# A change to a kernel

A Trainium2 kernel in Tile for eight cores. Each change is traced through the code before it is run; then its result is given, and at the end why.

## The inputs

From the reference program:

~~~python
D_MODEL = 1024
BATCH = 1
SEQ = 512
DEPTH = 2
GRID_W = 64
CTX_LEN = 256
N_MIXERS = 2
N_MLA = (DEPTH + 1) // 2
N_HYENA = DEPTH // 2
MLA_HEADS = 16
QK_NOPE = 64
QK_ROPE = 32
QK_DIM = QK_NOPE + QK_ROPE
V_HEAD = 64
Q_LORA = 512
KV_LORA = 256
ROPE_THETA = 10000.0
Q_BLOCK = 128
HY_BANDS = 16
HY_POS_DIM = 1 + 2 * HY_BANDS
HY_FILTER_HIDDEN = 64
HY_DECAY_SLOW = math.log(100.0) / 1.5
HY_DECAY_FAST = math.log(100.0) / 0.3
HY_FILTER_INIT = 0.02
D_FF = 2816
EPS = 1e-6
F32 = jnp.float32
kernel_name = 'hybrid_mla_hyena_prefix_dit'
~~~

The reference program's inputs, by name, type and shape, before any split over the cores:

~~~text
x: bfloat16 [1, 512, 1024]
c: bfloat16 [1, 1024]
ctx: bfloat16 [1, 256, 1024]
c_ctx: bfloat16 [1024]
mod_w: bfloat16 [2, 1024, 6144]
mod_b: bfloat16 [2, 6144]
norm_mix_g: bfloat16 [2, 1024]
norm_ffn_g: bfloat16 [2, 1024]
mla_w_dq: bfloat16 [1, 1024, 512]
mla_g_q: bfloat16 [1, 512]
mla_w_uq: bfloat16 [1, 512, 1536]
mla_w_dkv: bfloat16 [1, 1024, 288]
mla_g_kv: bfloat16 [1, 256]
mla_w_uk: bfloat16 [1, 256, 1024]
mla_w_uv: bfloat16 [1, 256, 1024]
mla_w_o: bfloat16 [1, 1024, 1024]
hy_w_in: bfloat16 [1, 1024, 3072]
hy_b_in: bfloat16 [1, 3072]
hy_conv_w: bfloat16 [1, 3, 3072]
hy_conv_b: bfloat16 [1, 3072]
hy_f_w1: bfloat16 [1, 33, 64]
hy_f_b1: bfloat16 [1, 64]
hy_f_freq1: bfloat16 [1, 64]
hy_f_w2: bfloat16 [1, 64, 64]
hy_f_b2: bfloat16 [1, 64]
hy_f_freq2: bfloat16 [1, 64]
hy_f_w3: bfloat16 [1, 64, 2048]
hy_decay: bfloat16 [1, 1024]
hy_d_bias: bfloat16 [1, 1024]
hy_w_out: bfloat16 [1, 1024, 1024]
hy_b_out: bfloat16 [1, 1024]
ffn_w_up: bfloat16 [2, 1024, 5632]
ffn_conv_w: bfloat16 [2, 3, 5632]
ffn_conv_b: bfloat16 [2, 5632]
ffn_w_down: bfloat16 [2, 2816, 1024]
final_g: bfloat16 [1024]
~~~

## The kernel

This version passes the check below. Parts that the changes do not touch are left out, as marked.

~~~python
import math
import ml_dtypes
import numpy as np
import concourse.bass as bass
from concourse import mybir
BF = mybir.dt.bfloat16
HF = mybir.dt.float16
F32 = mybir.dt.float32
I32 = mybir.dt.int32
ACT = mybir.ActivationFunctionType
ALU = mybir.AluOpType
AX = mybir.AxisListType
GROUP = [list(range(8))]
RANKS = ("core_a", "core_b", "hbm")
L = 512
FF = 352
EPS = 1e-6
SCALE = 1.0 / math.sqrt(96.0)
def input_shard_spec():
    return {
        "x": (None, RANKS, None),
        "ctx": (None, RANKS, None),
        "c": (None, RANKS),
        "c_ctx": (RANKS,),
        "mod_w": (None, RANKS, None),
        "mla_w_uq": (None, None, RANKS),
        "mla_w_uk": (None, None, RANKS),
        "mla_w_uv": (None, None, RANKS),
        "ffn_w_down": (None, RANKS, None),
        "hy_d_bias": (None, RANKS),
        "hy_decay": (None, RANKS),
    }
def _bf(a):
    return np.ascontiguousarray(np.asarray(a, dtype=np.float32).astype(ml_dtypes.bfloat16))
def _f32(a):
    return np.ascontiguousarray(np.asarray(a, dtype=np.float32))
def _rope_table(copies, scale=1.0):
    rows = L // 64
    row = np.repeat(np.arange(rows, dtype=np.float32), 64)
    col = np.tile(np.arange(64, dtype=np.float32), rows)
    half = 16
    inv = (10000.0 ** (-np.arange(0, half, 2, dtype=np.float32) / half)).astype(np.float32)
    ar, ac = row[:, None] * inv, col[:, None] * inv
    ang = np.concatenate([ar, ar, ac, ac], axis=-1)
    sign = np.where(np.arange(32) % 16 < 8, -1.0, 1.0)[:, None]
    cs = [np.cos(ang).T * scale] * copies + [np.sin(ang).T * sign * scale] * copies
    return _f32(np.concatenate(cs, axis=0))
def _pos_features():
    t = np.linspace(0.0, 1.0, L, dtype=np.float32)
    w = (2.0 * math.pi * np.arange(L, dtype=np.float32) / L).astype(np.float32)
    f = np.linspace(1e-4, 15, 16, dtype=np.float32)
    z = np.concatenate([t[:, None], np.cos(w[:, None] * f), -np.sin(w[:, None] * f)], axis=-1)
    return t, _f32(z.T)
def kernel(tc, ins, outs):
    nc = tc.nc
    pid = nc.partition_id()
    V, S, T, G, D = nc.vector, nc.scalar, nc.tensor, nc.gpsimd, nc.sync
    out = outs[0]
    n = np.arange(L, dtype=np.float64)
    ang = 2.0 * np.pi / 1024.0 * np.outer(n, n + 0.5)
    cs_lk = nc.inline_tensor(_bf(np.stack([np.cos(ang), np.sin(ang)])), name="cs_lk")
    cs_kl = nc.inline_tensor(_bf(np.stack([np.cos(ang).T, np.sin(ang).T]) / 32.0), name="cs_kl")
    rope_d = nc.inline_tensor(_rope_table(1), name="rope_d")
    ropeq_d = nc.inline_tensor(_rope_table(2, SCALE), name="ropeq_d")
    tvec, zfeat = _pos_features()
    zhi = _bf(zfeat)
    zf_d = nc.inline_tensor(np.concatenate([zhi, _bf(zfeat - zhi.astype(np.float32))], axis=0), name="zf_d")
    tv_d = nc.inline_tensor(_f32(-tvec.reshape(4, 128).T), name="tv_d")
    id_d = nc.inline_tensor(_bf(np.eye(128)), name="id_d")
    import contextlib
    with contextlib.ExitStack() as st:
        wp = st.enter_context(tc.sbuf_pool(name="wp", bufs=1))
        wk = st.enter_context(tc.sbuf_pool(name="wk", bufs=1))
        ps1 = tc.psum_pool(name="ps1", bufs=1)
        cur = {"p": ps1.__enter__(), "b": 3}
        ET = mybir.EngineType
        st.enter_context(tc.manual_schedule(engines={ET.PE, ET.Activation, ET.DVE, ET.Pool}))
        def sb(shape, dt, name, tag=None, bufs=None, pool=None):
            return (pool or wk).tile(list(shape), dt, name=name, tag=tag or name, bufs=bufs)
        def pt(shape, name, dt=F32, tag="b", bufs=None):
            bufs = bufs or cur["b"]
            return cur["p"].tile(list(shape), dt, name=name, tag=tag, bufs=bufs)
        def gate(load, after):
            tc.add_manual_dep(load.ins, after.ins.name,
                              mybir.DependencyInfo(mybir.DependencyClass.Sync, mybir.DependencyReason.DATA),
                              reason="load phase")
        cT = sb([128, 2], BF, "cT", pool=wp)
        modw = ins["mod_w"]
        mwa = sb([128, 2048], BF, "mwa", pool=wp)
        ident = sb([128, 128], BF, "ident", pool=wp)
        xc = sb([96, 1024], BF, "xc", pool=wp)
        D.dma_start(out=cT[:, 0:1], in_=ins["c"][0].rearrange("(p k) -> p k", k=1))
        S.dma_start(out=xc[0:64, :], in_=ins["x"][0])
        D.dma_start(out=cT[:, 1:2], in_=ins["c_ctx"][:].rearrange("(p k) -> p k", k=1))
        G.dma_start(out=ident[:], in_=id_d[:])
        D.dma_start(out=mwa[:, 0:1024], in_=modw[0, :, 0:1024])
        S.dma_start(out=xc[64:96, :], in_=ins["ctx"][0])
        D.dma_start(out=mwa[:, 1024:2048], in_=modw[0, :, 1024:2048])
        epst = sb([128, 1], F32, "epst")
        V.memset(epst[:], EPS)
        warm = sb([1, 2], F32, "warm")
        S.preload_act_table_set("natural_log_exp_and_others")
        rows2 = sb([118, 128], BF, "rows2", pool=wp)
        G.dma_start(out=rows2[0:96, :], in_=ins["mod_b"][:, :].rearrange("d (m p) -> (d m) p", p=128))
        G.dma_start(out=rows2[96:112, :], in_=ins["norm_mix_g"][:, :].rearrange("d (m p) -> (d m) p", p=128))
        G.dma_start(out=rows2[112:116, :], in_=ins["mla_g_q"][0].rearrange("(m p) -> m p", p=128))
        G.dma_start(out=rows2[116:118, :], in_=ins["mla_g_kv"][0].rearrange("(m p) -> m p", p=128))
        identh = sb([128, 128], HF, "identh", pool=wp)
        rows4 = sb([32, 128], BF, "rows4", pool=wp)
        wdkv = sb([128, 8, 288], BF, "wdkv", pool=wp)
        wdq = sb([128, 8, 512], BF, "wdq", pool=wp)
        rope = sb([128, L], F32, "rope", pool=wp)
        ropek = sb([128, 64], F32, "ropek", pool=wp)
        wuk = sb([128, 2, 128], BF, "wuk", pool=wp)
        wuv = sb([128, 2, 128], BF, "wuv", pool=wp)
        wuq = sb([128, 4, 192], BF, "wuq", pool=wp)
        mwb = sb([128, 4096], BF, "mwb", pool=wp)
        def loads_dkv(after, k):
            ld = D.dma_start(out=wdkv[:, k:k + 4, :], in_=ins["mla_w_dkv"][0].rearrange("(k p) n -> p k n", p=128)[:, k:k + 4, :])
            if after is not None:
                gate(ld, after)
        def loads_latent(after):
            def ld(o, i, q=D):
                gate(q.dma_start(out=o, in_=i), after)
            ld(wdq[:, 0:4, :], ins["mla_w_dq"][0].rearrange("(k p) n -> p k n", p=128)[:, 0:4, :])
            ld(wdq[:, 4:8, :], ins["mla_w_dq"][0].rearrange("(k p) n -> p k n", p=128)[:, 4:8, :])
            ld(ropek[64:128, :], rope_d[:, bass.ds(pid * 64, 64)])
            ld(wuk[:], ins["mla_w_uk"][0].rearrange("(k p) n -> p k n", p=128))
            ld(wuq[:], ins["mla_w_uq"][0].rearrange("(k p) n -> p k n", p=128))
            ld(wuv[:], ins["mla_w_uv"][0].rearrange("(k p) n -> p k n", p=128))
        def loads_q(after):
            gate(D.dma_start(out=rope[:], in_=ropeq_d[:]), after)
        def loads_mwb(after, hh):
                gate(D.dma_start(out=mwb[:, 2048 * hh:2048 * hh + 2048], in_=modw[0, :, 2048 + 2048 * hh:4096 + 2048 * hh]), after)
        wo = sb([128, 8, 1024], BF, "wo", pool=wp)
        rows1 = sb([64, 128], BF, "rows1", pool=wp)
        V.memset(rows1[:], 0.0)
        wup = [sb([128, 8, 2 * FF], BF, f"wup{l}", pool=wp) for l in range(2)]
        wdn = [sb([128, 3, 1024], BF, f"wdn{l}", pool=wp) for l in range(2)]
        tv = sb([128, 4], F32, "tv", pool=wp)
        decb = sb([128, 128], BF, "decb", pool=wp)
        win = sb([128, 8, 3, 128], BF, "win", pool=wp)
        wout = sb([128, 8, 1024], BF, "wout", pool=wp)
        fw1b = sb([66, 64], BF, "fw1b", pool=wp)
        fcol = sb([64, 4], BF, "fcol", pool=wp)
        zf = sb([66, L], BF, "zf", pool=wp)
        fw2b = sb([64, 64], BF, "fw2b", pool=wp)
        fw3b = sb([64, 2, 128], BF, "fw3b", pool=wp)
        def load_ffn(l, after, hh):
                src = ins["ffn_w_up"][l].rearrange("(k p) n -> p k n", p=128)
                for ag in range(2):
                    gate(D.dma_start(out=wup[l][:, 4 * hh:4 * hh + 4, FF * ag:FF * ag + FF],
                                     in_=src[:, 4 * hh:4 * hh + 4, bass.ds(pid * FF + 2816 * ag, FF)]), after)
        def load_down(l, after):
            gate(D.dma_start(out=wdn[l][:, 0:2, :], in_=ins["ffn_w_down"][l, 0:256].rearrange("(k p) n -> p k n", p=128)), after)
            gate(D.dma_start(out=wdn[l][0:96, 2, :], in_=ins["ffn_w_down"][l, 256:352]), after)
        def loads_attention(after):
            def ld(o, i):
                gate(D.dma_start(out=o, in_=i), after)
            big, small = [], []
            late["small"] = small
            for hh in range(4):
                big.append((wo[:, 2 * hh:2 * hh + 2, :],
                            ins["mla_w_o"][0].rearrange("(k p) n -> p k n", p=128)[:, 2 * hh:2 * hh + 2, :]))
            cw, cb = ins["ffn_conv_w"], ins["ffn_conv_b"]
            for ag in range(2):
                base = pid * FF + ag * 2816
                small.append((rows1[12 * ag:12 * ag + 12, :], cw.rearrange("l t n -> (l t) n")[:, bass.ds(base, 256)].rearrange("t (j p) -> t j p", p=128)))
                small.append((rows1[24 + 6 * ag:30 + 6 * ag, 0:96], cw[:, :, bass.ds(base + 256, 96)]))
                small.append((rows1[36 + 4 * ag:40 + 4 * ag, :], cb[:, bass.ds(base, 256)].rearrange("l (j p) -> l j p", p=128)))
                small.append((rows1[44 + 2 * ag:46 + 2 * ag, 0:96], cb[:, bass.ds(base + 256, 96)]))
            small.append((rows1[48:57, :], ins["hy_conv_w"][0].rearrange("t (g c) -> t g c", g=3)[:, :, bass.ds(pid * 128, 128)]))
            small.append((rows1[57:60, :], ins["hy_b_in"][0].rearrange("(g c) -> g c", g=3)[:, bass.ds(pid * 128, 128)]))
            small.append((rows1[60:63, :], ins["hy_conv_b"][0].rearrange("(g c) -> g c", g=3)[:, bass.ds(pid * 128, 128)]))
            small.append((rows1[63:64, :], ins["hy_d_bias"][:, :]))
            small.extend(pool_loads[11:])
            for i, b in enumerate(big):
                ld(*b)
                for c in small[2 * i:2 * i + 2]:
                    ld(*c)
        def loads_pool():
            small = []
            small.append((rows4[0:16, :], ins["norm_ffn_g"][:, :].rearrange("d (m p) -> (d m) p", p=128)))
            small.append((rows4[16:24, :], ins["final_g"][:].rearrange("(m p) -> m p", p=128)))
            small.append((rows4[24:32, :], ins["hy_b_out"][0].rearrange("(m p) -> m p", p=128)))
            for o, i in ((fcol[:, 0:1], "hy_f_b1"), (fcol[:, 1:2], "hy_f_freq1"), (fcol[:, 2:3], "hy_f_b2"), (fcol[:, 3:4], "hy_f_freq2")):
                small.append((o, ins[i][0].rearrange("(p k) -> p k", k=1)))
            small.append((decb[:], ins["hy_decay"][0:1, :].to_broadcast([128, 128])))
            small.append((tv[:], tv_d[:]))
            small.append((zf[:], zf_d[:]))
            small.append((fw1b[0:33, :], ins["hy_f_w1"][0]))
            small.append((fw1b[33:66, :], ins["hy_f_w1"][0]))
            small.append((fw2b[:], ins["hy_f_w2"][0]))
            small.append((fw3b[:], ins["hy_f_w3"][0].rearrange("h (a n) -> h a n", a=2)[:, :, bass.ds(pid * 128, 128)]))
            return small
        def loads_mod1(after):
            mw1 = sb([128, 6144], BF, "mw1", pool=wp, tag="mwb")
            for hh in range(4):
                gate(D.dma_start(out=mw1[:, 1536 * hh:1536 * hh + 1536], in_=modw[1, :, 1536 * hh:1536 * hh + 1536]), after)
            late.update(mw1=mw1)
            small = late["small"]
            for i in range(3):
                load_up0(i, after)
                for o, i_ in (small[8 + 2 * i:10 + 2 * i] if i < 2 else small[12:]):
                    gate(D.dma_start(out=o, in_=i_), after)
        def load_up0(i, after):
            src = ins["ffn_w_up"][0].rearrange("(k p) n -> p k n", p=128)
            hh, ag = i // 2, i % 2
            gate(D.dma_start(out=wup[0][:, 4 * hh:4 * hh + 4, FF * ag:FF * ag + FF],
                             in_=src[:, 4 * hh:4 * hh + 4, bass.ds(pid * FF + 2816 * ag, FF)]), after)
        def loads_tlk(after):
            def ld(o, i):
                gate(D.dma_start(out=o, in_=i), after)
            tlk = [sb([128, 4, L], BF, f"tlk{i}", pool=wp, tag=("mwa", "wdkv")[i]) for i in range(2)]
            for i in range(2):
                ld(tlk[i][:], cs_lk[i].rearrange("(k p) n -> p k n", p=128))
            late.update(tlk=tlk)
        late = {}
        def loads_hyena_in(after):
            def ld(o, i):
                gate(D.dma_start(out=o, in_=i), after)
            ld(wdn[0][:, 0:2, :], ins["ffn_w_down"][0, 0:256].rearrange("(k p) n -> p k n", p=128))
            ld(wdn[0][0:96, 2, :], ins["ffn_w_down"][0, 256:352])
            loads_tlk(after)
            for g in range(3):
                ld(win[:, :, g, :], ins["hy_w_in"][0].rearrange("(k p) n -> p k n", p=128)[:, :, bass.ds(pid * 128 + 1024 * g, 128)])
            load_wout(1, after)
        def loads_tkl(i, after):
            def ld(o, i):
                gate(D.dma_start(out=o, in_=i), after)
            if "tkl" not in late:
                late["tkl"] = sb([128, 2, 4, L], BF, "tkl", pool=wp, tag="wdq")
            ld(late["tkl"][:, i], cs_kl[i].rearrange("(k p) n -> p k n", p=128))
        def load_wout(hh, after):
            gate(D.dma_start(out=wout[:, 2 * hh:2 * hh + 2, :],
                             in_=ins["hy_w_out"][0].rearrange("(k p) n -> p k n", p=128)[:, 2 * hh:2 * hh + 2, :]), after)
        def copy_(eng, o, i):
            return eng.copy(o, i) if eng is S else eng.tensor_copy(o, i)
        ones = sb([128, 128], BF, "ones", pool=wp)
        V.memset(ones[:], 1.0)
        onesm = sb([128, 128], BF, "onesm", pool=wp)
        V.memset(onesm[:], 1.0 / 1024.0)
        def preload(func, ap):
            if func is ACT.Ln:
                S.preload_act_table_set("natural_log_exp_and_others")
            else:
                S.activation(warm[:, 0:1], ap, func, scale=0.0, bias=1.0)
        def rsqrt(ms_ps, n_, w, name):
            x = sb([128, w], F32, name + "x", tag="rsx", bufs=2)
            S.activation(x[0:n_, :], ms_ps, ACT.Ln, bias=epst[0:n_, :])
            y = sb([128, w], F32, name + "y", tag="rsy", bufs=2)
            S.activation(y[0:n_, :], x[0:n_, :], ACT.Exp, scale=-0.5)
            return y
        def bc_tok(v, k, t):
            return v.unsqueeze(1).to_broadcast([128, k, t])
        def bc_feat(v, k, t):
            return v.unsqueeze(2).to_broadcast([128, k, t])
        def transpose_rows(rows, nrows, name, eng, **pk):
            p = pt([128, nrows], name + "p", BF, **(pk or dict(tag="m", bufs=1)))
            T.transpose(p[:], rows[:], ident[0:nrows, 0:nrows])
            o = sb([128, nrows], F32, name)
            copy_(eng, o[:], p[:])
            return o
        def heat(n_, b=False):
            if cur["b"] == 3 and not b:
                p = pt([128, 2, 512], "heat", tag="w", bufs=2)[:, 0, :]
            else:
                p = pt([128, 512], "heat")[:]
            for _ in range(n_):
                T.matmul(p.rearrange("p (a b) -> p a b", a=4), lhsT=ones[:], rhs=ones[:].unsqueeze(1).to_broadcast([128, 4, 128]),
                         start=True, stop=True)
        def open_cc(outs_, n_):
            ctx = tc.collective(replica_groups=GROUP, shared_outs=outs_, sems=n_)
            return ctx, ctx.__enter__()
        def send(cc, i, dst, src, **pat):
            inc = cc.remote_dma_broadcast_einops(dst, src, remote_sem=cc.sems[i], **pat)
            cc.wait_inc(cc.sems[i], inc, acquire=[dst])
        kT = [sb([128, 768], HF, f"kT{h}") for h in range(2)]
        va = sb([128, 6, 2, 65], HF, "va")
# ... lines 280 to 305 left out
        for k in range(8):
            T.transpose(xtp[:, k, :], xc[:, 128 * k:128 * k + 128], ident[0:96, 0:96])
        sq = sb([128, 8, 96], BF, "sq")
        S.activation(sq[:], xtp[:], ACT.Square, scale=1.0 / 32.0)
# ... lines 310 to 312 left out
            def mm(i):
                for m in range(n_ * i, n_ * i + n_):
                    T.matmul(p[:, m, :], lhsT=w[:, 128 * m:128 * m + 128], rhs=sc[:, 0:nc_], start=True, stop=True)
            def done():
                o = sb([128, ntile * nc_], F32, name)
                cp = V.tensor_copy(o[:], p[:].rearrange("p m c -> p (m c)"))
                return o, cp
# ... lines 320 to 323 left out
        def mod_sum(g, n_, name):
            o = sb([128, n_], F32, name)
            V.tensor_reduce(o[:], g[:].rearrange("p r n -> p n r"), axis=AX.X, op=ALU.add)
            return o
        ma, cp = modmm(mwa, 16, 2, "ma")
        loads_latent(cp)
        send(cc1, 0, mga8[:], ma[:], repeat="R p c -> S p R c")
        ssp = pt([128, 96], "ssp")
        for k in range(8):
# ... lines 333 to 360 left out
        def rot_cols(dst, src):
            d = dst.rearrange("p k (a b c) -> p k a b c", a=2, b=2)
            s = src.rearrange("p k (a b c) -> p k a b c", a=2, b=2)
            for b in range(2):
                G.tensor_copy(d[:, :, :, b, :], s[:, :, :, 1 - b, :])
# ... lines 366 to 388 left out
        for m in range(2):
            lk = V.scalar_tensor_tensor(pkv[:, m, :], kvp[m][:], gkv[:, m:m + 1], rkv[:], ALU.mult, ALU.mult)
        send(cc1, 1, kvall[:], pkv[:], repeat="R p m t -> S p m (R t)")
        cqp = pt([128, 4, 64], "cqp", tag="w", bufs=2)
        for m in range(4):
# ... lines 394 to 404 left out
        for m in range(4):
            lq = V.scalar_tensor_tensor(pq[:, m, :], cqp[:, m, :], gq[:, m:m + 1], rq[:], ALU.mult, ALU.mult)
        send(cc1, 2, qall[:], pq[:], repeat="R p m t -> S p R m t")
        pool_loads = loads_pool()
        loads_q(lq)
# ... lines 410 to 423 left out
        for m in range(2):
            T.matmul(knp[:, 0, :], lhsT=wuk[:, m, :], rhs=kvall[:, m, 0:512], start=m == 0, stop=m == 1)
        for m in range(2):
            T.matmul(knp[:, 1, 0:256], lhsT=wuk[:, m, :], rhs=kvall[:, m, 512:768], start=m == 0, stop=m == 1)
        kn = knp[:].rearrange("p a b -> p (a b)")
        for h in range(2):
            V.tensor_copy(kT[h][64:96, :], kvall[64:96, 2, :])
        for h in range(2):
            copy_(S if h == 0 else V, kT[h][0:64, :], kn[64 * h:64 * h + 64, 0:768])
        vp = pt([128, 2, 512], "vp", tag="w", bufs=2)
        vpf = vp[:].rearrange("p a b -> p (a b)")
# ... lines 435 to 448 left out
        for h in range(2):
            S.mul(qT[h][0:64, :], qn[64 * h:64 * h + 64, :], SCALE)
            V.tensor_tensor(qT[h][64:96, :], t1[32 * h:32 * h + 32, :], t2[32 * h:32 * h + 32, :], ALU.add)
        nm = sb([128, 2, 4], HF, "nm")
        oq = sb([128, 4, 128], HF, "oq", tag="t1", bufs=5)
        mrow, pT, opp = {}, {}, {}
        def score(h, qt):
            sp = pt([128, 2, 512], f"sp{h}{qt}", tag="w", bufs=2)
            lq = qT[h][:, 128 * qt:128 * qt + 128]
            T.matmul(sp[:, 0, :], lhsT=lq, rhs=kT[h][:, 0:512], start=True, stop=True)
            T.matmul(sp[:, 1, 0:256], lhsT=lq, rhs=kT[h][:, 512:768], start=True, stop=True)
            V.tensor_reduce(nm[:, h, qt:qt + 1], sp[:].rearrange("p a b -> p (a b)")[:, 0:768], axis=AX.X,
                            op=ALU.max, negate=True)
        def maxrow(h, qt):
            if qt == 0:
                mrow[h] = pt([1, L], f"mrow{h}", tag="m", bufs=1)
            T.matmul(mrow[h][:, 128 * qt:128 * qt + 128], lhsT=nm[:, h, qt:qt + 1], rhs=identh[:], start=True, stop=True)
            if qt == 3:
                copy_(V if h else S, qT[h][96:97, :], mrow[h][:])
        def probs(h, j):
            if j == 0:
                pT[h] = sb([128, 6, L], HF, f"pT{h}", tag="pT", bufs=2)
            stp = pt([128, L], f"st{h}{j}")
            T.matmul(stp[:], lhsT=kT[h][:, 128 * j:128 * j + 128], rhs=qT[h][:], start=True, stop=True)
            S.activation(pT[h][:, j, :], stp[:], ACT.Exp)
        def values(h):
            op = pt([128, 4, 65], f"op{h}", tag="m", bufs=1)
            for qt in range(4):
                for j in range(6):
                    T.matmul(op[:, qt, :], lhsT=pT[h][:, j, 128 * qt:128 * qt + 128], rhs=va[:, j, h, :], start=j == 0, stop=j == 5)
            rc = sb([128, 4], F32, f"rc{h}")
            V.reciprocal(rc[:], op[:, :, 64])
            V.tensor_tensor(oq[:, :, 64 * h:64 * h + 64], op[:, :, 0:64], bc_feat(rc[:], 4, 64), ALU.mult)
        def make_A(mod, base, g, name):
            A = sb([128, 8], F32, name)
            V.scalar_tensor_tensor(A[:], mod[:, base:base + 8], 1.0, g, ALU.add, ALU.mult)
            return A
        def shift_vec(mod, base, name):
            o = sb([128, 8], HF, name)
            V.tensor_copy(o[:], mod[:, base:base + 8])
            return o
# ... lines 490 to 492 left out
            def mm(j):
                c0, c1_ = mts[j]
                for ag in range(2):
                    for k in range(8):
                        T.matmul(bwp[0:c1_ - c0, ag, j:j + 1], lhsT=wup[l][:, k, FF * ag + c0:FF * ag + c1_], rhs=Bv[:, k:k + 1],
                                 start=k == 0, stop=k == 7)
            parts = ((128, 0, 2), (96, 2, 3))
            nbw, bb = sb([128, 2, 3], F32, f"nbw{l}"), sb([128, 2, 3], F32, f"bb{l}")
            def grab():
                for n, j0, j1 in parts:
                    V.tensor_scalar(nbw[0:n, :, j0:j1], bwp[0:n, :, j0:j1], -1.0, None, ALU.mult)
            def finish():
                for (n, j0, j1), bias in zip(parts, (biasA[:, :, l, :], biasB[0:96, :, l:l + 1])):
                    V.tensor_tensor(bb[0:n, :, j0:j1], nbw[0:n, :, j0:j1], s3[0:n, l, :, j0:j1], ALU.mult)
                    V.tensor_tensor(bb[0:n, :, j0:j1], bias, bb[0:n, :, j0:j1], ALU.subtract)
                return nbw, bb
            return mm, grab, finish
        MAGIC = 1.5 * 2.0 ** 23
        side = {}
        def sin_pe(i, lhsT, rhs, early=False):
            p = pt([64, L], f"f{i}p", **(dict(tag="w", bufs=2) if early else {}))
            T.matmul(p[:], lhsT=lhsT, rhs=rhs, start=True, stop=True)
            return p
        def sin_a(i, p, E, early=False):
            t = sb([64, L], F32, f"ft{i}", tag="hT")
            if early:
                V.tensor_scalar(t[:], p[:], fs[:, i, 0:1], fs[:, i, 1:2], ALU.mult, ALU.add)
            else:
                S.activation(t[:], p[:], ACT.Identity, scale=fs[:, i, 0:1], bias=fs[:, i, 1:2])
            side["t"] = t
            def reduce_():
                r = sb([64, L], F32, f"fr{i}", tag="sq")
                E.tensor_scalar(r[:], t[:], MAGIC, MAGIC, ALU.add, ALU.subtract)
                E.tensor_tensor(t[:], t[:], r[:], ALU.subtract)
            return reduce_
        def sin_b(i):
            o = sb([64, L], HF, f"fo{i}", tag="t1", bufs=5)
            S.activation(o[:], side["t"][:], ACT.Sin, scale=2.0 * math.pi * (1.0 - 2.0 ** -22))
            side["h"] = o
# ... lines 532 to 536 left out
        mb0, cp = mb_done()
        send(cc1, 3, mgb8[:], mb0[:], repeat="R p c -> S p R c")
        loads_mod1(cp)
        score(1, 0)
# ... lines 541 to 587 left out
        load_up0(3, V.tensor_copy(oT[:], otp[:]))
        send(cc1, 4, oall[:], oT[:], rearrange="R p (S t) -> S p R t")
        v1, v4 = sb([128, 64], F32, "v1"), sb([128, 32], F32, "v4")
        V.tensor_copy(v1[:], v1p[:])
# ... lines 592 to 602 left out
        def residual_norm(produce, xin, gate_, A, cc, s0, halls, rall, name, hooks={}):
# ... lines 604 to 606 left out
            def stat(c):
                for mm in range(2):
                    T.matmul(sp[:], lhsT=onesm[:], rhs=sqs[c][:, mm, :], start=c == 0 and mm == 0, stop=c == 3 and mm == 1)
            for c in range(4):
# ... lines 611 to 616 left out
                for mm in range(2):
                    m = 2 * c + mm
                    V.scalar_tensor_tensor(xo[:, m, :], p[:, mm, :], gate_[:, m:m + 1], xin[:, m, :], ALU.mult, ALU.add)
                    S.mul(xa[:, mm, :], xo[:, m, :], A[:, m:m + 1])
                s2 = sb([128, 2, 64], BF, f"{name}q{c}", tag="nsq", bufs=2)
                V.tensor_tensor(s2[:], xo[:, 2 * c:2 * c + 2, :], xo[:, 2 * c:2 * c + 2, :], ALU.mult)
                sqs.append(s2)
                send(cc, s0 + c, halls[c][:], xa[:], repeat="R p m t -> S p R m t")
            if "pe" in hooks:
                hooks["pe"]()
            stat(3)
            r = rsqrt(sp[:], 128, 64, name + "r")
            send(cc, s0 + 4, rall[:], r[:, 0:64], repeat="R p t -> S p R t")
            return xo
        def out_proj(src, w, name):
            def produce(c):
                p = pt([128, 2, 64], f"{name}p{c}")
                for mm in range(2):
                    m = 2 * c + mm
                    for k in range(8):
                        T.matmul(p[:, mm, :], lhsT=w[:, k, 128 * m:128 * m + 128], rhs=src[:, k, :], start=k == 0, stop=k == 7)
                return p
            return produce
        def conv_pad(zr, n, nbw):
            G.tensor_copy(zr[0:n, 0:L + 2:L + 1], nbw.to_broadcast([n, 2]))
        def conv_zr(p, n, rall, zr):
            V.tensor_tensor(zr[0:n, 1:L + 1], p[0:n, :], rall[0:n].rearrange("p r t -> p (r t)"), ALU.mult)
        def conv_act(zr, n, w, b, name, y0_act):
            y = sb([128, L], HF, name, tag="th", bufs=4)
            if y0_act:
                S.activation(y[0:n, :], zr[0:n, 1:L + 1], ACT.Identity, bias=b, scale=w[1])
            t = sb([128, L], HF, name + "t", tag="taptmp", bufs=3)
            S.mul(t[0:n, :], zr[0:n, 0:L], w[0])
            return y, t
        def conv_taps(zr, y, t, n, w, b, y0_act, name):
            if not y0_act:
                V.tensor_scalar(y[0:n, :], zr[0:n, 1:L + 1], w[1], b, ALU.mult, ALU.add)
            t2 = sb([128, L], HF, name, tag="t2h", bufs=2)
            V.tensor_scalar(t2[0:n, :], zr[0:n, 2:L + 2], w[2], None, ALU.mult)
            V.tensor_tensor(y[0:n, :], y[0:n, :], t2[0:n, :], ALU.add)
            V.tensor_tensor(y[0:n, :], y[0:n, :], t[0:n, :], ALU.add)
# ... lines 658 to 661 left out
            def up(i, k0, k1):
                j, ag = tiles[i]
                c0, c1_ = mts[j]
                if i not in ps:
                    ps[i] = pt([128, L], f"up{l}{i}")
                for k in range(k0, k1):
                    mm = T.matmul(ps[i][0:n[i], :], lhsT=wup[l][:, k, FF * ag + c0:FF * ag + c1_],
                                  rhs=halls[k // 2][:, :, k % 2, :], start=k == 0, stop=k == 7)
                return mm
            return up, ps
        def ffn(l, ups, rall, bias, hooks, next_cc):
# ... lines 673 to 677 left out
            for i, (j, ag) in enumerate(tiles):
                w[i] = [v1[0:n[i], c:c + 1] for c in ([12 * ag + 6 * l + 2 * t + j for t in range(3)] if j < 2
                                                       else [24 + 6 * ag + 3 * l + t for t in range(3)])]
            def pad_(i):
                j, ag = tiles[i]
                zr[i] = sb([128, L + 2], HF, f"zr{l}{i}", tag="zr", bufs=4)
                conv_pad(zr[i], n[i], nbw[0:n[i], ag, j:j + 1])
            def bias_(i):
                j, ag = tiles[i]
                return bb[0:n[i], ag, j:j + 1]
            def zr_(i):
                conv_zr(ps[i], n[i], rall, zr[i])
                y[i], z[i] = conv_act(zr[i], n[i], w[i], bias_(i), f"y{l}{i}", i < 5)
            def taps(i):
                conv_taps(zr[i], y[i], z[i], n[i], w[i], bias_(i), i < 5, f"yt{l}{i}")
                z[i] = y[i]
            def silu_(i):
                s_ = sb([128, L], HF, f"sg{l}{i}", tag="sg", bufs=2)
                S.activation(s_[0:n[i], :], z[i][0:n[i], :], ACT.Silu)
                z[i] = s_
            def mult_(j):
                nn = n[2 * j]
                V.tensor_tensor(act[0:nn, j, :], z[2 * j][0:nn, :], z[2 * j + 1][0:nn, :], ALU.mult)
            def hook(i):
                if i in hooks:
                    hooks[i]()
# ... lines 704 to 717 left out
            for i in (2, 3, 4, 5):
                up(i, 0, 8)
                hook(("pe", i))
                if i == 4:
                    conv_zr(ps[4], n[4], rall, zr[4])
                else:
                    if i == 5:
                        cv = pt([128, L], f"cv{l}")
# ... lines 726 to 736 left out
                elif i % 2:
                    silu_(i - 1)
                else:
                    mult_(i // 2 - 1)
                    if i == 2:
# ... lines 742 to 749 left out
            def down(m, jj):
                if m not in dn:
                    dn[m] = pt([128, L], f"dn{l}{m}")
                for j in jj:
                    nn = mts[j][1] - mts[j][0]
                    mm = T.matmul(dn[m][:], lhsT=wdn[l][0:nn, j, 128 * m:128 * m + 128], rhs=act[0:nn, j, :], start=j == 0, stop=j == 2)
                return mm
            first = 4 if "filters" in hooks else 6
            for m in range(first):
                mm = down(m, (0, 1))
# ... lines 760 to 763 left out
            for c in range(4):
                for mm in range(2):
                    m = 2 * c + mm
                    down(m, (2,) if m < first else (0, 1, 2))
                    src = dn[m][:].rearrange("p (s t) -> p s t", s=8)
                    if m < 7:
                        copy_(V if mm else S, rsb[:, c, :, mm, :], src)
                    else:
                        V.tensor_copy(rsb[:, c, 0:4, mm, :], src[:, 0:4])
                        S.copy(rsb[:, c, 4:8, mm, :], src[:, 4:8])
                send(cc3, c, rcv[:, c], rsb[:, c], rearrange="R p S m t -> S p R m t")
                hook(("sent", c))
            def produce(c):
                sm = pt([128, 2, 64], f"sm{l}{c}")
                for R in range(8):
                    T.matmul(sm[:], lhsT=identh[:], rhs=rcv[:, c, R], start=R == 0, stop=R == 7)
                return sm
            return produce, c3, cc3, extra
        mod1 = sb([128, 48], F32, "mod1")
        fpq = sb([128, 2, 4, 128], BF, "fpq", tag="wq", pool=wp)
        H = sb([128, 3, 4, 128], HF, "H")
        dgf = sb([96, 2, 3, 96], HF, "dgf")
        dgh = sb([128, 2, 3, 128], HF, "dgh")
        dgd = sb([128, 128], HF, "dgd")
        def dg_builds():
            G.tensor_scalar(dgd[:], identh[:], v1[:, 63:64], None, ALU.mult)
            for t in range(3):
                for l in range(2):
                    G.tensor_scalar(dgf[:, l, t, :], identh[0:96, 0:96], v1[0:96, 30 + 3 * l + t:31 + 3 * l + t], None, ALU.mult)
                for g in range(2):
                    G.tensor_scalar(dgh[:, g, t, :], identh[:], v1[:, 48 + 3 * t + g:49 + 3 * t + g], None, ALU.mult)
        def ffn0_start():
            dg_builds()
            preload(ACT.Silu, epst[0:1, :])
            V.tensor_tensor(mod1[:], mod_sum(mg18, 48, "mg1s")[:], v2[:, 48:96], ALU.add)
            side["A3"] = make_A(mod1, 8, gmix[1], "A3")
            side["A4"] = make_A(mod1, 32, gffn[1], "A4")
            side["B3"] = shift_vec(mod1, 0, "B3")
            side["B4"] = shift_vec(mod1, 24, "B4")
        def filters_pe():
            f0r = pt([1, 128], "f0r")
            T.matmul(f0r[:], lhsT=side["h"][:, 0:1], rhs=fw3b[:, 0, :], start=True, stop=True)
            side["f0r"] = f0r
            for a in range(2):
                f3p = pt([128, 4, 128], f"f3p{a}")
                for lt in range(4):
                    T.matmul(f3p[:, lt, :], lhsT=side["h"][:, 128 * lt:128 * lt + 128], rhs=fwq[:, a, :], start=True, stop=True)
                side[f"f3p{a}"] = f3p
        def filters_dve(a):
            V.tensor_tensor(fpq[:, a], side[f"f3p{a}"][:], fwin[:], ALU.mult)
            V.tensor_tensor(fpq[0:1, a, 0, :], side["f0r"][:], fwin[0:1, 0, :], ALU.mult)
            if a:
                V.tensor_scalar(fpq[0:1, 1, 0, :], fpq[0:1, 0, 0, :], -1.0, None, ALU.mult)
        def filter_dft(a):
            hp = pt([128, 4, 128], f"hp{a}")
            for kt in range(4):
                for lt in range(4):
                    T.matmul(hp[:, kt, :], lhsT=late["tlk"][a][:, lt, 128 * kt:128 * kt + 128], rhs=fpq[:, a, lt, :],
                             start=lt == 0, stop=lt == 3)
            side[f"hp{a}"] = hp
        def hyena_bias_pe():
            bwp = pt([128, 3], "bwh")
            side["bwh"] = bwp
            for g in range(3):
                for k in range(8):
                    T.matmul(bwp[:, g:g + 1], lhsT=win[:, k, g, :], rhs=side["B3"][:, k:k + 1], start=k == 0, stop=k == 7)
        def hyena_bias():
            bwp = side["bwh"]
            nbw, bb = sb([128, 3], F32, "nbwh"), sb([128, 3], F32, "bbh")
            V.scalar_tensor_tensor(nbw[:], bwp[:], -1.0, v1[:, 57:60], ALU.mult, ALU.subtract)
            V.tensor_tensor(bb[:], nbw[:], s3h[:], ALU.mult)
            V.tensor_tensor(bb[:], v1[:, 60:63], bb[:], ALU.subtract)
            return nbw, bb
        def norm_bufs(name):
            hs = [sb([128, 8, 2, 64], HF, f"{name}h{c}", tag=("hallA", "hallA2", "hallB", "hallB2")[c]) for c in range(4)]
            return hs, sb([128, 8, 64], F32, name + "r", tag="rall")
        def next_cc0(rcv):
            hs, ra = norm_bufs("n2")
            ctx, cc = open_cc([rcv[:]] + [x[:] for x in hs] + [ra[:]], 9)
            return ctx, cc, (hs, ra)
        gffn = [v4[:, 8 * l:8 + 8 * l] for l in range(2)]
        gfin = v4[:, 16:24]
        bout = v4[:, 24:32]
        load_wout(0, cp1)
        send(cc1, 10, mg18[:], mb1[:], repeat="R p c -> S p R c")
        c1.__exit__(None, None, None)
        bw_mm0, bw_grab0, bw_fin0 = ffn_bias(0, B2)
        up0 = ffn_up(0, halls)
        x1 = residual_norm(out_proj(oall, wo, "x1"), xT[:, :, 0:64], mod0[:, 16:24], A2, cc1, 5, halls, rall, "x1",
                           {1: lambda: bw_mm0(0), 2: lambda: bw_mm0(1), 3: lambda: bw_mm0(2), "pe": lambda: (up0[0](0, 0, 2), up0[0](1, 0, 2))})
        bw_grab0()
        tapA = v1[:, 0:24].rearrange("p (a l t j) -> p a l t j", a=2, l=2, t=3)
        tapB = v1[:, 24:36].rearrange("p (a l t) -> p a l t", a=2, l=2)
        biasA = v1[:, 36:44].rearrange("p (a l j) -> p a l j", a=2, l=2)
        biasB = v1[:, 44:48].rearrange("p (a l) -> p a l", a=2)
        s3 = sb([128, 2, 2, 3], F32, "s3")
        V.memset(s3[:], 0.0)
        for l in range(2):
            for o, tap in ((s3[:, l, :, 0:2], lambda t: tapA[:, :, l, t, :]), (s3[0:96, l, :, 2:3], lambda t: tapB[0:96, :, l, t:t + 1])):
                V.tensor_tensor(o, tap(0), tap(1), ALU.add)
                V.tensor_tensor(o, o, tap(2), ALU.add)
        s3h = sb([128, 3], F32, "s3h")
        hyw = v1[:, 48:57].rearrange("p (t g) -> p t g", g=3)
        V.tensor_tensor(s3h[:], hyw[:, 0, :], hyw[:, 1, :], ALU.add)
        V.tensor_tensor(s3h[:], s3h[:], hyw[:, 2, :], ALU.add)
        bias0 = bw_fin0()
        sin_red()
        produce, c3, cc3, (halls, rall) = ffn(0, up0, rall, bias0, {
            "start": ffn0_start, "loads": loads_hyena_in, ("act", 0): lambda: sin_b(0),
            ("pe", 3): lambda: sin_a(1, sin_pe(1, fw2b[:], side["h"][:]), G)(), "sin": lambda: sin_b(1), "down": lambda mm: loads_tkl(0, mm), "filters": filters_pe, ("sent", 1): lambda: filters_dve(0), }, next_cc0)
        hz = {}
        def hin(g, k0, k1):
            if g not in hz:
                hz[g] = pt([128, L], f"hz{g}")
            for k in range(k0, k1):
                mm = T.matmul(hz[g][:], lhsT=win[:, k, g, :], rhs=halls[k // 2][:, :, k % 2, :], start=k == 0, stop=k == 7)
            return mm
        x2 = residual_norm(produce, x1, mod0[:, 40:48], side["A3"], cc3, 4, halls, rall, "x2",
                           {1: lambda: filter_dft(0), 3: hyena_bias_pe, "pe": lambda: (hin(2, 0, 2), hin(1, 0, 2))})
        filters_dve(1)
        bwh = hyena_bias()
        c3.__exit__(None, None, None)
        nbw, bb = bwh
        hw = {}
        for g in range(3):
            hw[g] = [v1[:, 48 + 3 * t + g:49 + 3 * t + g] for t in range(3)]
        hzr = [sb([128, L + 2], HF, f"hzr{g}", tag="zr", bufs=4) for g in range(3)]
        for g in (2, 1, 0):
            conv_pad(hzr[g], 128, nbw[:, g:g + 1])
        m1 = hin(2, 2, 4)
        hin(2, 4, 8)
        S.copy(H[:, 0], side["hp0"][:])
        S.copy(H[:, 2], H[:, 0])
        conv_zr(hz[2], 128, rall, hzr[2])
        z2, t2_ = conv_act(hzr[2], 128, hw[2], bb[:, 2:3], "hy2", True)
        hin(1, 2, 8)
        filter_dft(1)
        S.copy(H[:, 1], side["hp1"][:])
        t22 = sb([128, L], HF, "hyt2", tag="t2h", bufs=2)
        V.tensor_scalar(t22[:], hzr[2][:, 2:L + 2], hw[2][2], None, ALU.mult)
        conv_zr(hz[1], 128, rall, hzr[1])
        V.tensor_tensor(z2[:], z2[:], t22[:], ALU.add)
        V.tensor_tensor(z2[:], z2[:], t2_[:], ALU.add)
        def hconv(g):
            cv = pt([128, L], f"hcv{g}")
            for t in range(3):
                T.matmul(cv[:], lhsT=dgh[:, g, t, :], rhs=hzr[g][:, t:t + L], start=t == 0, stop=t == 2)
            return cv
        cv1 = hconv(1)
        vv = sb([128, L], HF, "vv", tag="t1", bufs=5)
        V.scalar_tensor_tensor(vv[:], cv1[:], bb[:, 1:2], z2[:], ALU.add, ALU.mult)
        hin(0, 0, 4)
        vtp = pt([128, L], "vtp", HF)
        for lt in range(4):
            T.transpose(vtp[:, 128 * lt:128 * lt + 128], vv[:, 128 * lt:128 * lt + 128], identh[:])
        vT = sb([128, 4, 128], HF, "vT", tag="t1", bufs=5)
        S.copy(vT[:], vtp[:].rearrange("p (a b) -> p a b", a=4))
        m2 = hin(0, 4, 8)
        loads_tkl(1, m1)
        load_wout(2, m1)
        load_wout(3, m1)
        load_ffn(1, m1, 0)
        conv_zr(hz[0], 128, rall, hzr[0])
        yall = sb([128, 8, 64], HF, "yall", tag="oall")
        halls3, rall3 = norm_bufs("n3")
        c4, cc4 = open_cc([yall[:]] + [x[:] for x in halls3] + [rall3[:]], 6)
        gb = sb([128, 8], F32, "gbout")
        gbi = G.tensor_tensor(gb[:], mod1[:, 16:24], bout, ALU.mult)
        load_ffn(1, gbi, 1)
        xb = sb([128, 8, 64], F32, "xb", tag="xT")
        G.tensor_tensor(xb[:], x2[:], bc_feat(gb[:], 8, 64), ALU.add)
        yp = pt([128, L], "yp")
        Y = sb([128, 2, 4, 128], HF, "Y", tag="wkpe", pool=wp)
        for half in range(2):
            Vs = []
            k0 = 2 * half
            for a in range(2):
                Vp = pt([128, 2, 128], f"Vp{half}{a}")
                for kt in range(2):
                    for lt in range(4):
                        T.matmul(Vp[:, kt, :], lhsT=late["tlk"][a][:, lt, 128 * (k0 + kt):128 * (k0 + kt) + 128], rhs=vT[:, lt, :],
                                 start=lt == 0, stop=lt == 3)
                vs = sb([128, 2, 128], HF, f"Vs{half}{a}", tag="Vs", bufs=4)
                S.mul(vs[:], Vp[:], 1.0 / 16.0)
                Vs.append(vs)
            P = [sb([128, 2, 2, 128], HF, f"pr{half}{i}", tag="pr", bufs=2) for i in range(2)]
            for a in range(2):
                V.tensor_tensor(P[a][:], Vs[a][:].unsqueeze(1).to_broadcast([128, 2, 2, 128]), H[:, a:a + 2, k0:k0 + 2, :], ALU.mult)
            V.tensor_tensor(Y[:, 0, k0:k0 + 2, :], P[0][:, 0], P[1][:, 0], ALU.add)
            V.tensor_tensor(Y[:, 1, k0:k0 + 2, :], P[1][:, 1], P[0][:, 1], ALU.subtract)
        cv0 = hconv(0)
        T.matmul(yp[:], lhsT=dgd[:], rhs=vv[:], start=True, stop=False)
        z0 = sb([128, L], HF, "hy0", tag="th", bufs=4)
        S.activation(z0[:], cv0[:], ACT.Identity, bias=bb[:, 0:1])
        for half in range(2):
            for a in range(2):
                for kt in range(2 * half, 2 * half + 2):
                    T.matmul(yp[:], lhsT=Y[:, a, kt, :], rhs=late["tkl"][:, a, kt, :], start=False,
                             stop=half == 1 and a == 1 and kt == 3)
        yo = sb([128, L], HF, "yo", tag="t1", bufs=5)
        V.tensor_tensor(yo[:], yp[:], z0[:], ALU.mult)
        send(cc4, 0, yall[:], yo[:], rearrange="R p (S t) -> S p R t")
        preload(ACT.Ln, Y[0:1, 0, 0, 0:1])
        bw_mm, bw_grab, bw_fin = ffn_bias(1, side["B4"])
        heat(7)
        up1 = ffn_up(1, halls3)
        x3 = residual_norm(out_proj(yall, wout, "x3"), xb, mod1[:, 16:24], side["A4"], cc4, 1, halls3, rall3, "x3",
                           {1: lambda: bw_mm(0), 2: lambda: bw_mm(1), 3: lambda: bw_mm(2), "pe": lambda: (up1[0](0, 0, 2), up1[0](1, 0, 2))})
        bw_grab()
        bias1 = bw_fin()
        c4.__exit__(None, None, None)
        fallt = sb([64, 2, 8, 512], BF, "fallt", tag="wo", pool=wp)
        def next_cc1(rcv):
            ctx, cc = open_cc([rcv[:], fallt[:]], 6)
            return ctx, cc, None
        produce, c5, cc5, _ = ffn(1, up1, rall3, bias1, {"start": lambda: preload(ACT.Silu, epst[0:1, :]), "loads": lambda mm: load_down(1, mm)}, next_cc1)
        gate2 = mod1[:, 40:48]
        x4 = sb([128, 8, 64], F32, "x4", tag="xres", bufs=2)
        stp = pt([64, 1], "fst", tag="m", bufs=1)
        fp = [pt([64, 512], f"fp{i}", HF) for i in range(2)]
        sqs, xgs = [], []
        def fin_pe(c):
            for mm in range(2):
                m = 2 * c + mm
                T.transpose(fp[m // 4][:, 128 * (m % 4):128 * (m % 4) + 128], xgs[c][:, mm, :], identh[:])
                T.matmul(stp[:], lhsT=sqs[c][:, mm, :], rhs=onesm[:, 0:1], start=m == 0, stop=m == 7)
        for c in range(4):
            p = produce(c)
            if c:
                fin_pe(c - 1)
            xg = sb([128, 2, 64], HF, f"xg{c}", tag="xa", bufs=4)
            for mm in range(2):
                m = 2 * c + mm
                V.scalar_tensor_tensor(x4[:, m, :], p[:, mm, :], gate2[:, m:m + 1], x3[:, m, :], ALU.mult, ALU.add)
                S.mul(xg[:, mm, :], x4[:, m, :], gfin[:, m:m + 1])
            s2 = sb([128, 2, 64], BF, f"fq{c}", tag="nsq", bufs=2)
            V.tensor_tensor(s2[:], x4[:, 2 * c:2 * c + 2, :], x4[:, 2 * c:2 * c + 2, :], ALU.mult)
            sqs.append(s2)
            xgs.append(xg)
        fin_pe(3)
        rf = rsqrt(stp[:], 64, 1, "rf")
        fo = [sb([64, 512], BF, f"fo{i}", tag=("xc", "wuk")[i], pool=wp) for i in range(2)]
        ov = out[0].rearrange("(r t) (h f) -> h t r f", r=8, h=2)
        S.mul(fo[0][:], fp[0][:], rf[0:64, 0:1])
        V.tensor_scalar(fo[1][:], fp[1][:], rf[0:64, 0:1], None, ALU.mult)
        for i in range(2):
            send(cc5, 4 + i, fallt[:, i], fo[i][:], repeat="R p f -> S p R f")
        c5.__exit__(None, None, None)
        D.dma_start(out=ov[0], in_=fallt[:, 0])
        S.dma_start(out=ov[1], in_=fallt[:, 1])
~~~

## The check

Each version is built for the chip and then run in the instruction-level simulator with its race detector on. The run must end, and the outputs must be finite and agree with the reference within bounds. A version can fail by a data race, a semaphore race, a deadlock, NaN or inf, wrong values, a read of memory that it has not written, or a refusal by the build. The simulator fills memory that was never written with NaN and refuses most reads of bytes that still belong to an earlier tile. Tile gives a tile its slot at its first write; tiles of one tag take their slots in the order in which the code first writes them, while other ready work may be reordered; a deadlock over slots is found when the kernel is built.

## Change 1, to the kernel above

~~~diff
--- before.py
+++ after.py
@@ -3,6 +3,8 @@
 import numpy as np
 import concourse.bass as bass
 from concourse import mybir
+from concourse.libnrt import PhysicalAddress
+from concourse.replica_groups import get_dma_mask_from_physical, logical_to_physical_core_id
 BF = mybir.dt.bfloat16
 HF = mybir.dt.float16
 F32 = mybir.dt.float32
@@ -972,7 +974,7 @@
         bw_grab()
         bias1 = bw_fin()
         c4.__exit__(None, None, None)
-        fallt = sb([64, 2, 8, 512], BF, "fallt", tag="wo", pool=wp)
+        fallt = sb([64, 8, 1024], BF, "fallt", tag="wo", pool=wp)
         def next_cc1(rcv):
             ctx, cc = open_cc([rcv[:], fallt[:]], 6)
             return ctx, cc, None
@@ -1002,12 +1004,20 @@
             xgs.append(xg)
         fin_pe(3)
         rf = rsqrt(stp[:], 64, 1, "rf")
-        fo = [sb([64, 512], BF, f"fo{i}", tag=("xc", "wuk")[i], pool=wp) for i in range(2)]
-        ov = out[0].rearrange("(r t) (h f) -> h t r f", r=8, h=2)
-        S.mul(fo[0][:], fp[0][:], rf[0:64, 0:1])
-        V.tensor_scalar(fo[1][:], fp[1][:], rf[0:64, 0:1], None, ALU.mult)
-        for i in range(2):
-            send(cc5, 4 + i, fallt[:, i], fo[i][:], repeat="R p f -> S p R f")
+        fo = sb([64, 1024], BF, "fo", tag="xc", pool=wp)
+        S.mul(fo[:, 0:512], fp[0][:], rf[0:64, 0:1])
+        V.tensor_scalar(fo[:, 512:1024], fp[1][:], rf[0:64, 0:1], None, ALU.mult)
+        for arm in tc.SwitchCoreId([ET.Pool], n=128):
+            me = arm.logical % 8
+            phys = [logical_to_physical_core_id(arm.logical - me + r) for r in range(8)]
+            masks = [get_dma_mask_from_physical(phys[r], phys[0]) if r else 0 for r in range(8)]
+            if me:
+                to = PhysicalAddress.from_phys(phys[0])
+                cc5.remote_dma(fallt[:, me, :], fo[:], remote_sem=cc5.sems[4], pid=to.pnc, routing_id=to.rid, dma_engine_mask=masks[me])
+            else:
+                cc5.wait_inc(cc5.sems[4], sum(m.bit_count() for m in masks), acquire=[fallt[:]])
         c5.__exit__(None, None, None)
-        D.dma_start(out=ov[0], in_=fallt[:, 0])
-        S.dma_start(out=ov[1], in_=fallt[:, 1])
+        ov = out[0].rearrange("(r t) f -> t r f", r=8)
+        S.dma_start(out=ov[:, 0], in_=fo[:])
+        D.dma_start(out=ov[:, 1:5], in_=fallt[:, 1:5])
+        S.dma_start(out=ov[:, 5:8], in_=fallt[:, 5:8])
~~~

### Trace

1. The diff, hunk by hunk.
- Imports: `PhysicalAddress`, `get_dma_mask_from_physical`, `logical_to_physical_core_id`.
- `fallt`: shape `[64, 2, 8, 512]` becomes `[64, 8, 1024]`, BF, tag `wo`, pool `wp`.
- `fo`: two `[64, 512]` tiles on tags `xc` and `wuk` become one `[64, 1024]` tile on tag `xc`. The S and V writes go to its column halves.
- The two `send(cc5, 4 + i, ...)` calls are removed. A `SwitchCoreId` on Pool takes their place, with `cc5.remote_dma` on `cc5.sems[4]` where `me` is nonzero and `cc5.wait_inc` where `me` is 0.
- The output: `ov` becomes `t r f`. Three DMAs write block 0 from `fo`, blocks 1 to 4 from `fallt`, and blocks 5 to 7 from `fallt`.

2. Sizes and slots. The old `fallt` is 2 x 8 x 512 x 2 = 16384 bytes per partition; the new one is 8 x 1024 x 2 = 16384. `wo` is 8 x 1024 x 2 = 16384, so the slot fits exactly. `fo` is 1024 x 2 = 2048 bytes, and `xc` as `[96, 1024]` BF is also 2048. The `wuk` tag loses a late user. No space grows.

3. Do the two writers of `fo` collide? `S.mul(fo[:, 0:512], fp[0][:], rf[0:64, 0:1])` and `V.tensor_scalar(fo[:, 512:1024], fp[1][:], ...)` write disjoint columns and read different PSUM tiles. The scalar `rf[0:64, 0:1]` is read by both after the same Exp as before. The outputs are bf16 in SBUF, so the 4-byte rule for PSUM writes does not apply. Together the halves cover all 1024 columns before the DMA reads `fo[:]`. Is the old `xc` still needed? Its printed readers are the `T.transpose(xtp[:, k, :], xc[...])` loop near the start, and the passing code already reused tag `xc` at this place. This closes on the disjoint slices.

4. The arms, by hand. For `arm.logical = 0`: `me = 0`, `phys` covers logical 0 to 7, `masks[0] = 0`, and the arm waits for the sum of the bit counts of `masks[1..7]`. For `arm.logical = 1`: `me = 1`, logical - me + r again gives 0 to 7, and the arm sends `fo[:]` to `fallt[:, 1, :]` on core 0 with `masks[1]`. For `arm.logical = 7`: destination `fallt[:, 7, :]`, with `masks[7]`. The same expression `masks[r]` feeds both the sender's mask and the receiver's sum. If each selected DMA engine posts one increment, core 0's total matches. How `remote_dma` counts is builder behaviour that is not printed, so no fault is charged here.

5. Can the wait on core 0 be met early by another increment? `sems[4]` of `cc5` has only these seven senders. The `ffn` sends use `send(cc3, c, ...)` with indices c = 0 to 3 on the context that `next_cc1` opened. `open_cc([rcv[:], fallt[:]], 6)` makes six semaphores, and index 5 is now unused. Core 0 waits for the full sum, so no subset of the senders satisfies it. The Trainium skill's DMA page says that only the full count means that the data has landed, and the full sum respects that. This closes for core 0.

6. Shapes and bounds. The destination `fallt[:, me, :]` is `[64, 1024]`, equal to `fo[:]`. `out[0]` is `[512, 1024]`; `(r t) f -> t r f` with r = 8 gives `[64, 8, 1024]`. `ov[:, 1:5]` is `[64, 4, 1024]`, as is `fallt[:, 1:5]`; `ov[:, 5:8]` and `fallt[:, 5:8]` are both `[64, 3, 1024]`. `ov[:, 0]` matches `fo[:]`. The SBUF partition stays in dim 0, so the DMA rule about later dims stepping partitions is kept. On core 0 all eight row blocks are covered once. Block 0 is its own `fo`, which needs no transfer.

7. Is the remote write into core 0 safe against the old `wo`? The printed readers of `wo` are in `out_proj(oall, wo, "x1")`, long before `fallt` is made. The handshake for shared outputs belongs to the collective, which still receives `fallt[:]` in `open_cc`. The line in `ffn` that calls `next_cc` is left out. No fault is shown here.

8. Who writes `fallt` on cores 1 to 7? Before the change, `send(cc5, 4 + i, fallt[:, i], fo[i][:], repeat="R p f -> S p R f")` delivered every rank's block to every core, and each core waited through `wait_inc(..., acquire=[dst])`. Now `to = PhysicalAddress.from_phys(phys[0])` is the only destination. The nonzero arms hold no receive and no wait. No other printed line writes `fallt`: `rcv` is a separate shared output, and there is no memset.

9. Do cores 1 to 7 nevertheless read it? The lines `D.dma_start(out=ov[:, 1:5], in_=fallt[:, 1:5])` and `S.dma_start(out=ov[:, 5:8], in_=fallt[:, 5:8])` stand after the loop over arms, at the outer level, so all eight cores run them. On core 3, for example, `fo[:]` was sent to `fallt[:, 3, :]` in core 0's SBUF, and core 3's own slot received nothing. Its reads cover seven blocks of 2048 bytes per partition on 64 partitions, all unwritten under the name `fallt`.

10. What do those bytes hold? The slot has the tag `wo`, filled earlier by the four loads of `ins["mla_w_o"]` in `loads_attention`. On cores 1 to 7 the bytes are therefore the earlier tile's weights, not never-touched memory. The check refuses most reads of bytes that still belong to an earlier tile. Could a dependency make this legal? The `acquire=[fallt[:]]` in the arm for `me == 0` may satisfy the tile's bookkeeping for all arms at build time, so the build need not complain. But an ordering edge writes no bytes on core 3, and the run of core 3 still reads `wo`'s data.

11. Would a check of core 0's output alone hide this? Core 0's values look right by steps 4 to 6. The refusal concerns the read itself on another core, and does not depend on whether that core's `out` is compared. If every core's output were compared, core 3 would also put its own block at `ov[:, 0]`, where rank 0's rows belong. That is a second fault only under that condition.

12. Neighbours at the end. The DMA of `ov[:, 0]` and the remote send both only read `fo`, so they do not conflict. `c5.__exit__` precedes the output DMAs, as before.

13. Weighing. Core 0's gather is consistent: slots, shapes and counts close. The fault certain on every schedule is that seven cores read `fallt[:, 1:8]`, which nothing writes there and whose slot holds `wo`. Wrong values on those cores would come later. Some doubt remains over how strictly the shared output's bytes are tracked on cores that receive nothing, which leaves room for a pass if only core 0 is judged. The forecast is a refused read of another tile's data.

Verdict before the run: it reads memory that it has not written, or goes out of bounds (chance of passing: 27 in 100).

### Result

The version read memory that it had not written, or went out of bounds.

~~~text
concourse.bass_interp.WorkerFailure: Worker process crashed during simulation: 2 (exit code 1), 3 (exit code 1), 4 (exit code 1), 5 (exit code 1), 6 (exit code 1), 7 (exit code 1), 8 (exit code 1)
Worker 2 raised RuntimeError: Attempt to read data for sbuf tensor fallt_1752 (id: 225) accessed memory that's potentially conflicting with
- wo_142 (line 81, id: 23)
(The other workers' errors are in this exception's `raised`, and on stderr.)
~~~

## Trying a fix

Steps 8 to 10 already found this. Workers 2 to 8, seven of the eight, read `fallt` (id 225), whose bytes still belong to `wo` (id 23). The core-0 gather needs both reads of `fallt`, and the write of `ov[:, 0]`, in the `me == 0` arm, after its declared count.

~~~diff
--- before.py
+++ after.py
@@ -1008,4 +1008,5 @@
         S.mul(fo[:, 0:512], fp[0][:], rf[0:64, 0:1])
         V.tensor_scalar(fo[:, 512:1024], fp[1][:], rf[0:64, 0:1], None, ALU.mult)
+        ov = out[0].rearrange("(r t) f -> t r f", r=8)
         for arm in tc.SwitchCoreId([ET.Pool], n=128):
             me = arm.logical % 8
@@ -1017,7 +1018,5 @@
             else:
                 cc5.wait_inc(cc5.sems[4], sum(m.bit_count() for m in masks), acquire=[fallt[:]])
+                G.dma_start(out=ov[:, 0], in_=fo[:])
+                G.dma_start(out=ov[:, 1:8], in_=fallt[:, 1:8])
         c5.__exit__(None, None, None)
-        ov = out[0].rearrange("(r t) f -> t r f", r=8)
-        S.dma_start(out=ov[:, 0], in_=fo[:])
-        D.dma_start(out=ov[:, 1:5], in_=fallt[:, 1:5])
-        S.dma_start(out=ov[:, 5:8], in_=fallt[:, 5:8])
~~~

Cores 1 to 7 no longer read `fallt`, and core 0 reads it on Pool, the only engine of the switch, after the full count of its own arm. The slot and shapes are unchanged. The main risk is that `out` of the other seven cores is compared too: it would stay unwritten. Smaller risks are the increment count of `remote_dma`, not yet shown right, and a Pool wait inside an arm before `c5.__exit__`. Chance of passing: 66 in 100.

The patched version passed the check.

The pass confirms that confining the reads to core 0's arm cures the fault; the patched version was not run on a chip. "Workers 2 to 8 ... read `fallt`" goes past the message, which prints only Worker 2's read; the other six are listed as crashed, and by the code they run the same reads. The try says that the gather "needs" the write of `ov[:, 0]` in the arm too; that DMA reads only `fo`, which every core writes, so the reported fault did not require moving it. The patch leaves `out` on cores 1 to 7 unwritten by these lines, which the pass suggests goes uncompared, and gives up issuing from S and D.

## Why change 1 failed

The rule that decides the case, that most reads of bytes that still belong to an earlier tile are refused, comes from the check and the message. Before the change, the two `send` calls with `repeat="R p f -> S p R f"` delivered every rank's block to every core, so the reads at the outer level had data everywhere.

By the code, a chip (not run) would copy stale weights into those cores' `out` blocks while core 0's data path is unaffected; likely only the checker objects.

The trace in hindsight. The forecast was right, and steps 8 to 10 decided it.

Step 4's "the arm waits for the sum" is false: `wait_inc` only declares the count, and the reads of `fallt` wait for it. Step 5's "Core 0 waits" is loose in the same way, though its point holds for the reads of `fallt`, which wait for the full sum. Step 8's "each core waited through" `wait_inc` repeats the slip: there too `wait_inc` only declared the count, and later accesses of `dst` waited.

Step 5 took `cc3` to be the `next_cc1` context across left-out lines of `ffn`; step 7 left the handshake open, and the passing run reports no fault there. The same run bears out the count that step 4 could not check.

Step 11's second fault, a core's own block at `ov[:, 0]`, is gone from the patched version, where only core 0 writes `ov`. The pass suggests that the outputs of the other cores go uncompared.

To carry over. When a broadcast to all cores becomes a transfer to one core, check that the reads after the arms still have a writer on every core that runs them, especially where the receive tile reuses an earlier tile's slot.
